# A change to a kernel

A Trainium2 kernel in raw Bass for eight cores. Each change is traced through the code before it is run; then its result is given, and at the end why.

## The reference

~~~python
import jax, jax.numpy as jnp
from jax import lax
import numpy as np
D_MODEL = 1024
BATCH = 4
SEQ = 4096
DEPTH = 1
DEC_BATCH = 16
DEC_SEQ = 16
PAST_LEN = 2048
CHUNK = 64
D_MIX = D_MODEL
D_POOL = D_MIX // 2
D_CONV = D_MIX - D_POOL
POOL_WINDOWS = (2, 4, 8, 16)
N_POOL_GROUPS = len(POOL_WINDOWS)
POOL_GROUP = D_POOL // N_POOL_GROUPS
POOL_STATE = max(POOL_WINDOWS) - 1
N_CONV_HEADS = 8
CONV_WIDTH = 3
CONV_STATE = CONV_WIDTH - 1
D_IN = D_POOL + 3 * D_CONV
N_MEM = 256
N_XHEADS = 4
XHEAD_DIM = D_MODEL // N_XHEADS
D_FF = 4 * D_MODEL
EPS = 1e-6
kernel_name = 'hybrid_pool_conv_stream_encoder_step'
def rmsnorm(x, g):
    x32 = x.astype(jnp.float32)
    y = x32 * lax.rsqrt(jnp.mean(jnp.square(x32), axis=-1, keepdims=True) + EPS)
    return (y * g.astype(jnp.float32)).astype(x.dtype)
def group_rmsnorm(y, g, n_groups):
    b, t, d = y.shape
    y32 = y.astype(jnp.float32).reshape(b, t, n_groups, d // n_groups)
    y32 = y32 * lax.rsqrt(jnp.mean(jnp.square(y32), axis=-1, keepdims=True) + EPS)
    return (y32.reshape(b, t, d) * g.astype(jnp.float32)).astype(y.dtype)
def pool_mix(u_ext, start_pos, w_pool, pool_scale):
    b, l, _ = u_ext.shape
    t = l - POOL_STATE
    u32 = u_ext.astype(jnp.float32)
    cs = jnp.cumsum(jnp.pad(u32, ((0, 0), (1, 0), (0, 0))), axis=1)
    pos = start_pos + jnp.arange(t, dtype=jnp.int32)
    lo = POOL_STATE + 1
    outs = []
    for gi, w in enumerate(POOL_WINDOWS):
        sl = slice(gi * POOL_GROUP, (gi + 1) * POOL_GROUP)
        win_sum = cs[:, lo:lo + t, sl] - cs[:, lo - w:lo - w + t, sl]
        cnt = jnp.minimum(pos + 1, w).astype(jnp.float32)[None, :, None]
        outs.append(win_sum / cnt - u32[:, POOL_STATE:, sl])
    pooled = jnp.stack(outs, axis=2)
    mapped = jnp.einsum('btgc,gcd->btgd', pooled, w_pool.astype(jnp.float32))
    return (mapped.reshape(b, t, D_POOL) * pool_scale.astype(jnp.float32)).astype(u_ext.dtype)
def conv_mix(bg, cg, h, conv_prev, w_conv):
    v = cg * h
    v_ext = jnp.concatenate([conv_prev.astype(v.dtype), v], axis=1)
    t = v.shape[1]
    z = sum(w_conv[k] * v_ext[:, k:k + t] for k in range(CONV_WIDTH))
    return bg * z, v_ext[:, -CONV_STATE:]
def memory_kv(mem, g_mem, w_k, w_v):
    m = rmsnorm(mem, g_mem)
    k = jnp.einsum('bmd,dhe->bmhe', m, w_k)
    v = jnp.einsum('bmd,dhe->bmhe', m, w_v)
    return k, v
def cross_attn(xn, mem_k, mem_v, w_q, w_co):
    q = jnp.einsum('btd,dhe->bthe', xn, w_q)
    s = jnp.einsum('bthe,bmhe->bhtm', q, mem_k).astype(jnp.float32) * (XHEAD_DIM ** -0.5)
    p = jax.nn.softmax(s, axis=-1).astype(mem_v.dtype)
    o = jnp.einsum('bhtm,bmhe->bthe', p, mem_v)
    return jnp.einsum('bthe,hed->btd', o, w_co)
def encoder_layer(x, pool_prev, conv_prev, start_pos, mem_k, mem_v,
                  g_mix_pre, w_in, w_pool, pool_scale, w_conv, g_pool_out, g_conv_out, w_out,
                  g_mix_post, g_x_pre, w_q, w_co, g_x_post, g_ff_pre, w_up, w_down, g_ff_post):
    xn = rmsnorm(x, g_mix_pre)
    proj = xn @ w_in
    u, bg, cg, h = jnp.split(proj, [D_POOL, D_POOL + D_CONV, D_POOL + 2 * D_CONV], axis=-1)
    u_ext = jnp.concatenate([pool_prev.astype(u.dtype), u], axis=1)
    y_pool = pool_mix(u_ext, start_pos, w_pool, pool_scale)
    y_conv, conv_state = conv_mix(bg, cg, h, conv_prev, w_conv)
    merged = jnp.concatenate([group_rmsnorm(y_pool, g_pool_out, N_POOL_GROUPS),
                              group_rmsnorm(y_conv, g_conv_out, N_CONV_HEADS)], axis=-1)
    x = x + rmsnorm(merged @ w_out, g_mix_post)
    x = x + rmsnorm(cross_attn(rmsnorm(x, g_x_pre), mem_k, mem_v, w_q, w_co), g_x_post)
    hid = jnp.square(jax.nn.relu(rmsnorm(x, g_ff_pre) @ w_up))
    x = x + rmsnorm(hid @ w_down, g_ff_post)
    return x, u_ext[:, -POOL_STATE:], conv_state
def setup_inputs(seed: int = 0) -> dict:
    key = jax.random.key(seed)
    ks = iter(jax.random.split(key, 40))
    def nrm(shape, scale):
        return jax.random.normal(next(ks), shape, jnp.float32) * scale
    def gain(shape):
        return 1.0 + nrm(shape, 0.05)
    L = DEPTH
    return {
        'x_prompt': nrm((BATCH, SEQ, D_MODEL), 1.0),
        'x_sample': nrm((DEC_BATCH, DEC_SEQ, D_MODEL), 1.0),
        'state_pool': nrm((L, DEC_BATCH, POOL_STATE, D_POOL), 1.0),
        'state_conv': nrm((L, DEC_BATCH, CONV_STATE, D_CONV), 1.0),
        'cache_mem_k': nrm((L, DEC_BATCH, N_MEM, N_XHEADS, XHEAD_DIM), 1.0),
        'cache_mem_v': nrm((L, DEC_BATCH, N_MEM, N_XHEADS, XHEAD_DIM), 1.0),
        'mem_prompt': nrm((BATCH, N_MEM, D_MODEL), 1.0),
        'g_mix_pre': gain((L, D_MODEL)),
        'w_in': nrm((L, D_MODEL, D_IN), D_MODEL ** -0.5),
        'w_pool': nrm((L, N_POOL_GROUPS, POOL_GROUP, POOL_GROUP), POOL_GROUP ** -0.5),
        'pool_scale': 0.5 + nrm((L, D_POOL), 0.1),
        'w_conv': nrm((L, CONV_WIDTH, D_CONV), CONV_WIDTH ** -0.5),
        'g_pool_out': gain((L, D_POOL)),
        'g_conv_out': gain((L, D_CONV)),
        'w_out': nrm((L, D_MIX, D_MODEL), D_MIX ** -0.5),
        'g_mix_post': gain((L, D_MODEL)),
        'g_mem': gain((L, D_MODEL)),
        'w_k': nrm((L, D_MODEL, N_XHEADS, XHEAD_DIM), D_MODEL ** -0.5),
        'w_v': nrm((L, D_MODEL, N_XHEADS, XHEAD_DIM), D_MODEL ** -0.5),
        'g_x_pre': gain((L, D_MODEL)),
        'w_q': nrm((L, D_MODEL, N_XHEADS, XHEAD_DIM), D_MODEL ** -0.5),
        'w_co': nrm((L, N_XHEADS, XHEAD_DIM, D_MODEL), D_MODEL ** -0.5),
        'g_x_post': gain((L, D_MODEL)),
        'g_ff_pre': gain((L, D_MODEL)),
        'w_up': nrm((L, D_MODEL, D_FF), D_MODEL ** -0.5),
        'w_down': nrm((L, D_FF, D_MODEL), D_FF ** -0.5),
        'g_ff_post': gain((L, D_MODEL)),
    }
def reference(x_prompt, x_sample, state_pool, state_conv, cache_mem_k, cache_mem_v, mem_prompt,
              g_mix_pre, w_in, w_pool, pool_scale, w_conv, g_pool_out, g_conv_out, w_out,
              g_mix_post, g_mem, w_k, w_v, g_x_pre, w_q, w_co, g_x_post,
              g_ff_pre, w_up, w_down, g_ff_post):
    yp, ys = x_prompt, x_sample
    bp = x_prompt.shape[0]
    pool_p, conv_p, mk_p, mv_p, pool_s, conv_s = [], [], [], [], [], []
    for l in range(DEPTH):
        lw = (g_mix_pre[l], w_in[l], w_pool[l], pool_scale[l], w_conv[l], g_pool_out[l],
              g_conv_out[l], w_out[l], g_mix_post[l], g_x_pre[l], w_q[l], w_co[l], g_x_post[l],
              g_ff_pre[l], w_up[l], w_down[l], g_ff_post[l])
        mk, mv = memory_kv(mem_prompt, g_mem[l], w_k[l], w_v[l])
        zero_pool = jnp.zeros((bp, POOL_STATE, D_POOL), yp.dtype)
        zero_conv = jnp.zeros((bp, CONV_STATE, D_CONV), yp.dtype)
        yp, sp, cp = encoder_layer(yp, zero_pool, zero_conv, 0, mk, mv, *lw)
        ys, ss, cs = encoder_layer(ys, state_pool[l], state_conv[l], PAST_LEN,
                                   cache_mem_k[l], cache_mem_v[l], *lw)
        pool_p.append(sp); conv_p.append(cp); mk_p.append(mk); mv_p.append(mv)
        pool_s.append(ss); conv_s.append(cs)
    return (yp, ys, jnp.stack(pool_p), jnp.stack(conv_p), jnp.stack(mk_p), jnp.stack(mv_p),
            jnp.stack(pool_s), jnp.stack(conv_s))
~~~

## The kernel

This version passes the check below. Parts that the changes do not touch are left out, as marked.

~~~python
import numpy as np
import concourse.bass as bass
import concourse.mybir as mybir
from concourse.bass_utils import run_bass_kernel_spmd
F32 = mybir.dt.float32
BF16 = mybir.dt.bfloat16
AF = mybir.ActivationFunctionType
ALU = mybir.AluOpType
_ESZ = {F32: 4, BF16: 2, mybir.dt.int32: 4, mybir.dt.uint8: 1}
def _esz(dt):
    return _ESZ[dt]
def ap_rects(ap):
    t = ap.tensor
    name = t.name
    esz = _esz(ap.dtype)
    a = list(ap.ap)
    off = int(ap.offset)
    space = str(t.space)
    if "DRAM" in space.upper() or "HBM" in space.upper():
        lo = off
        hi = off
        for st, cnt in a:
# ... lines 23 to 52 left out
        lo = c0
        hi = c0
# ... lines 55 to 65 left out
    for lo, hi in rs:
# ... lines 67 to 71 left out
def _ov(r, q):
    return r[0] < q[1] and q[0] < r[1] and r[2] < q[3] and q[2] < r[3]
def _covers(big, small):
    return big[0] <= small[0] and big[1] >= small[1] and big[2] <= small[2] and big[3] >= small[3]
# ... lines 76 to 78 left out
    def __init__(self, eng, fn, is_dma, name):
        self.eng = eng
        self.fn = fn
        self.is_dma = is_dma
        self.deps = {}
        self.needs_signal = False
        self.sigval = None
        self.sem = None
        self.semval = None
        self.name = name
# ... lines 89 to 106 left out
    def __init__(self, rect, writer, readers):
        self.rect = rect
        self.writer = writer
        self.readers = readers
class Prog:
    ENGS = ["pe", "act", "dve", "pool", "sp"]
    def __init__(self, nc, n_dma_sems=None):
        self.nc = nc
        self.ops = {e: [] for e in self.ENGS}
        self.state = {}
        self.n_dma_sems = n_dma_sems or {"sp": 20, "pool": 10, "act": 6}
        self.dma_rr = {e: 0 for e in self.ENGS}
        self.dma_last = {}
    def add(self, eng, fn, reads=(), writes=(), dma=False, name=""):
# ... lines 121 to 165 left out
    def emit(self, final_wait_eng="sp"):
# ... lines 167 to 191 left out
        for e in ("pe", "act", "dve", "pool"):
            esem[e] = stack.enter_context(nc.semaphore("s_" + e))
        dsem = {}
        for e, n in self.n_dma_sems.items():
            for s in range(n):
                if (e, s) in self.dma_last:
                    dsem[(e, s)] = stack.enter_context(nc.semaphore("d_%s_%d" % (e, s)))
        def run(e, eng):
            seen = {}
            for op in self.ops[e]:
                waits = {}
                for p in plan[op]:
# ... lines 204 to 210 left out
                    if seen.get(kk, 0) >= v:
                        continue
                    if kk not in waits or waits[kk][1] < v:
                        waits[kk] = (k, v)
                for kk, (k, v) in waits.items():
# ... lines 216 to 222 left out
            if e == final_wait_eng:
                for key, last in self.dma_last.items():
                    k = dsem[key]
                    if seen.get(id(k), 0) < last.semval:
                        eng.wait_ge(k, last.semval)
        with nc.Block() as block:
            @block.tensor
            def _(eng):
                run("pe", eng)
            @block.scalar
            def _(eng):
                run("act", eng)
            @block.vector
            def _(eng):
                run("dve", eng)
            @block.gpsimd
            def _(eng):
                run("pool", eng)
            @block.sync
            def _(eng):
                run("sp", eng)
        stack.close()
    def stats(self):
        return {e: len(self.ops[e]) for e in self.ENGS}
NCORES = 8
D = 1024
TP = 2048
EPS = 1e-6
RING = 6
XH = 16
NB = 8
XW = 16 + NB * 128 + 32
MW = NB * 128 + 32
UW = 16 + NB * 128 + 64
VW = 2 + NB * 128 + 36
A_TILES = [[(0, 272), (272, 656), (656, 1072)], [(16, 528), (528, 1040)]]
F_TILES = [[(16, 368), (368, 720), (720, 1072)], [(16, 528), (528, 1040)]]
Q_TILES = [F_TILES[0], [(16, 400), (400, 784), (784, 1040)]]
SMP = "s"
def _blocks():
    out = []
    for g in range(2):
        out += [("w_in", 0, 0), ("w_in", 0, 2), ("w_in", 0, 3), ("w_in", 0, 1), ("w_out", 0, 0), ("w_out", 0, 1)]
        out += [("w_q", 0, 0), ("w_q", 0, 1)]
        if g == 0:
            out += [("w_k", 0, 0), ("w_k", 0, 1), ("w_v", 0, 0), ("w_v", 0, 1)]
        out += [("w_co", 0, 0), ("w_co", 0, 1)]
        out += [("w_up", 0, c) for c in range(8)]
        out += [("w_down", q, h) for h in range(2) for q in range(4)]
    return out
def build_program():
    nc = bass.Bass("TRN2", target_bir_lowering=False)
    P = Prog(nc, n_dma_sems={"sp": 24, "pool": 12, "act": 2})
    def din(name, shape, dt=F32):
        return nc.dram_tensor(name, list(shape), dt, kind="ExternalInput")
    def dout(name, shape, dt=F32):
        return nc.dram_tensor(name, list(shape), dt, kind="ExternalOutput")
# ... lines 280 to 291 left out
    o_pool_p = dout("pool_p", [16, 512]); o_conv_p = dout("conv_p", [2, 512])
    o_mk = dout("mk", [128, D]); o_mv = dout("mv", [128, D])
    o_pool_s = dout("pool_s", [32, 512]); o_conv_s = dout("conv_s", [4, 512])
    kvsc = nc.dram_tensor("kvsc", [128, 4096], BF16, kind="Internal")
    def sb(name, shape, dt=F32):
        return nc.alloc_sbuf_tensor(name, list(shape), dt)
    X = sb("X", [128, (NB + 1) * D])
    stg = sb("stg", [128, 2 * D])
    xT = sb("xT", [128, 8 * XW], BF16)
    mg = sb("mg", [128, 9216], BF16)
# ... lines 302 to 313 left out
    hu = sb("hu", [128, 64]); hv = sb("hv", [128, 8])
    psum = nc.alloc_psum_tensor("psum", [128, 4096], F32)
    psumb = psum.bitcast(BF16)
    unb = un.bitcast(BF16)
    mgf = mg.bitcast(F32)
    stgb = stg.bitcast(BF16)
    def uf(off, n):
        return un[:, off // 4: off // 4 + n]
    def ub(off, n):
        return unb[:, off // 2: off // 2 + n]
# ... lines 324 to 327 left out
    def pick(ids):
        i = min(ids, key=lambda k: lru[k])
        lru_n[0] += 1
        lru[i] = lru_n[0]
        return i
    def bank():
        i = pick(bset[0])
        return psum[:, i * 512:(i + 1) * 512]
    def tbank():
        i = pick(tset[0])
        return psum[:, i * 512:(i + 1) * 512], psumb[:, i * 1024:(i + 1) * 1024]
    def pair():
        i = min((0, 2, 4), key=lambda k: max(lru[k], lru[k + 1]))
        lru_n[0] += 1
        lru[i] = lru[i + 1] = lru_n[0]
        return psum[:, i * 512:(i + 2) * 512]
    def mm(out, lhsT, rhs, start, stop):
        P.add("pe", lambda e: e.matmul(out, lhsT=lhsT, rhs=rhs, start=start, stop=stop),
              reads=[lhsT, rhs], writes=[out])
    def tr(out, in_, idn):
        P.add("pe", lambda e: e.transpose(out=out, in_=in_, identity=idn), reads=[in_, idn], writes=[out])
    def act(out, in_, func, scale=1.0, bias=None, accum=None):
        rd = [in_]
        wr = [out]
        kw = {}
        if bias is not None:
            kw["bias"] = bias
            rd.append(bias)
        if not isinstance(scale, float):
            rd.append(scale)
        if accum is not None:
            kw["accum_out"] = accum
            wr.append(accum)
        P.add("act", lambda e: e.activation(out=out, in_=in_, func=func, scale=scale, **kw), reads=rd, writes=wr)
    def tt(out, in0, in1, op):
        P.add("dve", lambda e: e.tensor_tensor(out=out, in0=in0, in1=in1, op=op), reads=[in0, in1], writes=[out])
    def ts(out, in0, s1, op0):
        rd = [in0] + ([] if isinstance(s1, float) else [s1])
        P.add("dve", lambda e: e.tensor_scalar(out=out, in0=in0, scalar1=s1, scalar2=None, op0=op0),
              reads=rd, writes=[out])
    def stt(out, in0, scalar, in1, op0, op1):
        rd = [in0, in1] + ([] if isinstance(scalar, float) else [scalar])
        P.add("dve", lambda e: e.scalar_tensor_tensor(out=out, in0=in0, scalar=scalar, in1=in1, op0=op0, op1=op1),
              reads=rd, writes=[out])
    def vcopy(out, in_):
        P.add("dve", lambda e: e.tensor_copy(out=out, in_=in_), reads=[in_], writes=[out])
    def vrecip(out, in_):
        P.add("dve", lambda e: e.reciprocal(out=out, in_=in_), reads=[in_], writes=[out])
    def vnegmax(out, in_):
        P.add("dve", lambda e: e.tensor_reduce(out=out, in_=in_, axis=mybir.AxisListType.X, op=ALU.max, negate=True),
              reads=[in_], writes=[out])
    def vmemset(ap, v):
        P.add("dve", lambda e: e.memset(ap, v), writes=[ap])
    def dma(q, out, in_, rd=True, wr=True):
        P.add(q, lambda e: e.dma_start(out=out, in_=in_), reads=[in_] if rd else [], writes=[out] if wr else [],
              dma=True)
# ... lines 384 to 386 left out
    due = []
    def later(n, fn):
        order[0] += 1
        due.append((now[0] + n + (0 if inside[0] else 1), order[0], fn))
    def tick():
        now[0] += 1
        inside[0] = True
        while True:
            ready = [d for d in due if d[0] <= now[0]]
            if not ready:
                break
            d = min(ready, key=lambda r: r[0:2])
            due.remove(d)
            d[2]()
        inside[0] = False
    def drain():
        while due:
            tick()
    seq = _blocks()
    class Stream:
        def __init__(self):
            self.issued = 0
            self.pos = 0
            self.avail = list(range(RING))
            self.slot_of = {}
            self.held = []
        def view(self, i):
            return ring[self.slot_of[i]][:, :].rearrange("p (kc n) -> p kc n", kc=8)
        def load_first(self):
            wn, r, c = seq[0]
            self.slot_of[0] = self.avail.pop(0)
            dst = self.view(0)
            for k in range(2):
                src = wd[wn][r * 1024 + k * 512:r * 1024 + (k + 1) * 512, c * 512:(c + 1) * 512].rearrange(
                    "(kc p) n -> p kc n", p=128)
                d = dst[:, k * 4:(k + 1) * 4, :]
                P.add("pool", lambda e, src=src, d=d: e.dma_start(out=d, in_=src), reads=[halo] if k == 0 else [],
                      writes=[d], dma=True)
            self.issued = 1
            return dst[:, 0:4, :]
        def load(self, after=None):
            while self.issued < len(seq) and self.avail:
                wn, r, c = seq[self.issued]
                self.slot_of[self.issued] = self.avail.pop(0)
                src = wd[wn][r * 1024:(r + 1) * 1024, c * 512:(c + 1) * 512].rearrange("(kc p) n -> p kc n", p=128)
                dst = self.view(self.issued)
                P.add("pool", lambda e, src=src, dst=dst: e.dma_start(out=dst, in_=src),
                      reads=[] if after is None else [after], writes=[dst], dma=True)
                self.issued += 1
        def next(self):
            i = self.pos
            self.pos += 1
            self.held.append(i)
            return self.view(i)
        def free(self, k=0):
            i = self.held.pop(k)
            self.avail.append(self.slot_of[i])
            self.load()
    stream = Stream()
    def rows(blk):
        return 32 if blk == SMP else 128
    def xcol(blk):
        return 16 + NB * 128 if blk == SMP else 16 + 128 * blk
    def Xs(blk):
        k = NB if blk == SMP else blk
        return X[0:rows(blk), k * D:(k + 1) * D]
    def stat(k, j, r):
        return st[0:r, k * 8 + j:k * 8 + j + 1]
    def skey(blk):
        return NB if blk == SMP else blk
    def rstd(ss, t, o, n):
        act(t, ss, AF.Ln, scale=1.0 / n, bias=epsb[0:t.shape[0], 0:1])
        act(o, t, AF.Exp, scale=-0.5)
    xs_rr = [0]
    def pre_a(Xap, r, key, on_act=False, xs=None):
        if xs is None:
            k = xs_rr[0] % 2
            xs_rr[0] += 1
            xs = xsb[0:r, k * D:(k + 1) * D]
        act(xs, Xap, AF.Square, accum=stat(key, 3, r))
        rstd(stat(key, 3, r), stat(key, 4, r), stat(key, 5, r), D)
        if on_act:
            act(xs, Xap, AF.Copy, scale=stat(key, 5, r))
        else:
            ts(xs, Xap, stat(key, 5, r), ALU.mult)
        return xs
    def pre_b(xs, r, gi, dst3):
        tb = tbank()[1]
        for c in range(8):
            tr(tb[:, c * 128:c * 128 + r], xs[:, c * 128:(c + 1) * 128], idb[0:r, 0:r])
        src = tb.rearrange("p (c t) -> p c t", c=8)[:, :, 0:r]
        gb = gcs[:, gi * 8:(gi + 1) * 8].unsqueeze(2).to_broadcast([128, 8, r])
        tt(dst3, src, gb, ALU.mult)
    xT3 = xT[:, :].rearrange("p (c t) -> p c t", c=8)
    mg3 = mg[:, 0:8 * MW].rearrange("p (c t) -> p c t", c=8)
    def proj(w, jj, lo, hi):
        out = bank()[:, 0:hi - lo]
        for kc in range(8):
            mm(out, w[:, kc, jj * 128:(jj + 1) * 128], xT3[:, kc, lo:hi], kc == 0, kc == 7)
        return out
    WCO = lambda k, cc: pvt[:, 4 + k * 4 + cc: 5 + k * 4 + cc]
    GCO = lambda cc: pvt[:, 20 + cc:21 + cc]
    def load_gp(n):
        dma("sp", gp[:, :], gd[n][0:1, :].broadcast_to([128, D]), rd=False)
    U_OFF = 0
    V_OFF = 4 * UW * 4
    P_OFF = V_OFF + 4 * VW * 4
    S_OFF = P_OFF + 4 * MW * 2
    SW = [464, 528]
    sA_OFF = S_OFF
    sB_OFF = [sA_OFF + 16 * w for w in SW]
    SQ_OFF = [sB_OFF[g] + 12 * SW[g] for g in range(2)]
    RF_OFF = [o + 3072 for o in SQ_OFF]
    U3 = uf(U_OFF, 4 * UW).rearrange("p (g t) -> p g t", g=4)
    V3 = uf(V_OFF, 4 * VW).rearrange("p (g t) -> p g t", g=4)
    Z3 = uf(U_OFF, 4 * MW).rearrange("p (g t) -> p g t", g=4)
    PL3 = ub(P_OFF, 4 * MW).rearrange("p (g t) -> p g t", g=4)
    US = lambda g, lo, hi: U3[:, g, 16 + NB * 128:UW].rearrange("p (b c) -> p b c", b=2)[:, :, lo:hi]
    VS = lambda g, lo, hi: V3[:, g, 2 + NB * 128:VW].rearrange("p (b c) -> p b c", b=2)[:, :, lo:hi]
    PEND = 16 + NB * 128
    def b2(ap):
        return ap.rearrange("p (b c) -> p b c", b=2)
    def ev_u(g, ps, lo, hi):
        h1 = min(hi, PEND)
        act(U3[:, g, lo:h1], ps[:, 0:h1 - lo], AF.Copy)
        if hi > PEND:
            act(US(g, 16, 32), b2(ps[:, PEND - lo:hi - lo]), AF.Copy)
    def ev_C(cc, ps, lo, hi):
        l1 = max(lo, 14)
        h1 = min(hi, PEND)
        act(V3[:, cc, l1 - 14:h1 - 14], ps[:, l1 - lo:h1 - lo], AF.Copy)
        if hi > PEND:
            act(VS(cc, 2, 18), b2(ps[:, PEND - lo:hi - lo]), AF.Copy)
    def ev_h(cc, ps, lo, hi):
        l1 = max(lo, 14)
        h1 = min(hi, PEND)
        v = V3[:, cc, l1 - 14:h1 - 14]
        tt(v, ps[:, l1 - lo:h1 - lo], v, ALU.mult)
        if hi > PEND:
            v = VS(cc, 2, 18)
            tt(v, b2(ps[:, PEND - lo:hi - lo]), v, ALU.mult)
    def pool_ops(grp, lo, hi):
        l1 = max(lo, 16)
        h1 = UW if hi > PEND else hi
        W = h1 - l1 + 16
        sA = uf(sA_OFF, 4 * W).rearrange("p (g t) -> p g t", g=4)
        sB = uf(sB_OFF[grp], 3 * W).rearrange("p (g t) -> p g t", g=3)
        u = U3[:, :, l1 - 16:h1]
        p1 = min(hi, PEND)
        n = p1 - l1
        cur = (sA[:, 0, :], sB[:, 0, :], sA[:, 2, :], sB[:, 2, :])
        def fin(g):
            w = 2 << g
            stt(PL3[:, g, l1 - 16:p1 - 16], cur[g][:, 16:16 + n], 1.0 / w, U3[:, g, l1:p1], ALU.mult, ALU.subtract)
            if grp == 0 and lo == 0:
                tmp = uf(RF_OFF[0], 16)
                tt(tmp, cur[g][:, 16:32], invcs[:, g * 16:(g + 1) * 16], ALU.mult)
                tt(PL3[:, g, 0:16], tmp, U3[:, g, 16:32], ALU.subtract)
            if hi > PEND:
                cs = b2(cur[g][:, 16 + n:W])[:, :, 16:32]
                stt(b2(PL3[:, g, NB * 128:MW]), cs, 1.0 / w, US(g, 16, 32), ALU.mult, ALU.subtract)
        return [lambda: tt(sA[:, :, 1:W], u[:, :, 1:W], u[:, :, 0:W - 1], ALU.add),
                lambda: fin(0),
                lambda: tt(sB[:, :, 3:W], sA[:, 1:4, 3:W], sA[:, 1:4, 1:W - 2], ALU.add),
                lambda: fin(1),
                lambda: tt(sA[:, 2:4, 7:W], sB[:, 1:3, 7:W], sB[:, 1:3, 3:W - 4], ALU.add),
                lambda: fin(2),
                lambda: tt(sB[:, 2, 15:W], sA[:, 3, 15:W], sA[:, 3, 7:W - 8], ALU.add),
                lambda: fin(3)]
    nrm_rr = [0]
    def norm_fin(grp, sq, n, wmat, cnt, src, scal, dst):
        k = nrm_rr[0] % 2
        o2 = tbank()[0][:, 0:n]
        mm(o2, wmat[:, :], sq, True, True)
        rf = uf(RF_OFF[grp] + 2048 * k, n)
        act(rf, o2, AF.Ln, scale=1.0 / cnt, bias=epsb[:, 0:1])
        act(rf, rf, AF.Exp, scale=-0.5)
        nrm_rr[0] += 1
        later(1, lambda: stt(dst, src, scal, rf, ALU.mult, ALU.mult))
    sq_rr = [0]
    def sq_slot(grp, n):
        k = sq_rr[0] % 3
        sq_rr[0] += 1
        return ub(SQ_OFF[grp] + 1024 * k, n)
    def pool_map(grp, g, lo, hi):
        l1 = max(lo, 16) - 16
        h1 = hi - 16
        n = h1 - l1
        out = bank()[:, 0:n]
        mm(out, wpool[:, g * 128:(g + 1) * 128], PL3[:, g, l1:h1], True, True)
        sq = sq_slot(grp, n)
        act(sq, out, AF.Square, scale=pvt[:, g:g + 1])
        later(1, lambda: norm_fin(grp, sq, n, ones, 128, out, psg[:, g:g + 1], mg3[:, g, l1:h1]))
    def conv_a(cc, lo, hi):
        l1 = max(lo, 16) - 16
        h1 = min(hi, PEND) - 16
        act(Z3[:, cc, l1:h1], V3[:, cc, l1:h1], AF.Copy, scale=WCO(0, cc))
        if hi > PEND:
            act(b2(Z3[:, cc, NB * 128:MW]), VS(cc, 0, 16), AF.Copy, scale=WCO(0, cc))
    def conv_b(cc, lo, hi):
        l1 = max(lo, 16) - 16
        h1 = min(hi, PEND) - 16
        z = Z3[:, cc, l1:h1]
        stt(z, V3[:, cc, l1 + 1:h1 + 1], WCO(1, cc), z, ALU.mult, ALU.add)
        stt(z, V3[:, cc, l1 + 2:h1 + 2], WCO(2, cc), z, ALU.mult, ALU.add)
        if hi > PEND:
            z = b2(Z3[:, cc, NB * 128:MW])
            stt(z, VS(cc, 1, 17), WCO(1, cc), z, ALU.mult, ALU.add)
            stt(z, VS(cc, 2, 18), WCO(2, cc), z, ALU.mult, ALU.add)
    def mix_B(grp, w, cc, lo, hi):
        lo = max(lo, 16)
        n = hi - lo
        ps = proj(w, cc, lo, hi)
        y = Z3[:, cc, lo - 16:hi - 16]
        tt(y, ps, y, ALU.mult)
        sq = sq_slot(grp, n)
        act(sq, y, AF.Square)
        later(2, lambda: norm_fin(grp, sq, n, bd64, 64, y, GCO(cc), mg3[:, 4 + cc, lo - 16:hi - 16]))
    def state_out(grp, src, n, dst):
        ms = uf(65536, 512)[0:n, :]
        tb = tbank()[0]
        for g in range(4):
            tr(tb[0:n, g * 128:(g + 1) * 128], src(g), idf[:, :])
        vcopy(ms, tb[0:n, :])
        dma("sp", dst, ms, wr=False)
    POOL_AT = [{(0, 2): 0, (1, 0): 1, (1, 1): 2}, {(0, 1): 0, (1, 0): 1}]
    MAP_AT = [{(1, 2): 0, (2, 0): 1, (2, 1): 2}, {(1, 0): 0, (2, 0): 1}]
    USs = U3[:, :, 16 + NB * 128:UW].rearrange("p g (b c) -> p g b c", b=2)
    VSs = V3[:, :, 2 + NB * 128:VW].rearrange("p g (b c) -> p g b c", b=2)
    def stage_A(grp, fill):
        tiles = A_TILES[grp]
        nt = len(tiles)
        poolq = []
        convq = []
        conv_left = set((cc, t) for t in range(nt) for cc in range(4))
        n_unit = 0
        def pool_some(n):
            for _ in range(n):
                if poolq:
                    poolq.pop(0)[1]()
        def conv_some():
            if convq:
                cc, t = convq.pop(0)
                conv_b(cc, *tiles[t])
                conv_left.discard((cc, t))
        def conv_start(cc, t):
            conv_a(cc, *tiles[t])
            convq.append((cc, t))
        for ph in range(4):
            w = stream.next()
            for t, (lo, hi) in enumerate(tiles):
                if (ph, t) in POOL_AT[grp]:
                    tp = POOL_AT[grp][(ph, t)]
                    poolq.extend((tp, f) for f in pool_ops(grp, *tiles[tp]))
                for jj in range(4):
                    if ph == 0:
                        ev_u(jj, proj(w, jj, lo, hi), lo, hi)
                    elif ph == 1:
                        ev_C(jj, proj(w, jj, lo, hi), lo, hi)
                    elif ph == 2:
                        ev_h(jj, proj(w, jj, lo, hi), lo, hi)
                        later(1, lambda jj=jj, t=t: conv_start(jj, t))
                    else:
                        while (jj, t) in conv_left:
                            conv_some()
                        mix_B(grp, w, jj, lo, hi)
                    if (ph, t) in MAP_AT[grp]:
                        tm = MAP_AT[grp][(ph, t)]
                        while any(q[0] <= tm for q in poolq):
                            pool_some(1)
                        pool_map(grp, jj, *tiles[tm])
                    fill(ph, t, jj)
                    tick()
                    pool_some(2 if ph == 0 or (ph, t) == (1, 0) else 1)
                    n_unit += 1
                    if (ph == 2 and t > 0 and n_unit % 4 != 2) or (ph == 3 and n_unit % 2 == 0):
                        conv_some()
                if ph == 1 and t == nt - 1:
                    while poolq:
                        pool_some(1)
                    vcopy(hu[:, :].rearrange("p (g c) -> p g c", g=4), U3[:, :, PEND - 16:PEND])
                    if grp == 0:
                        ut = mgf[:, 4224:4352]
                        vcopy(ut.rearrange("p (g b c) -> p g b c", g=4, b=2), USs[:, :, :, 16:32])
                        later(3, lambda ut=ut: state_out(grp, lambda g: ut[:, g * 32:(g + 1) * 32], 32, o_pool_s[:, :]))
                    else:
                        later(3, lambda: state_out(grp, lambda g: hu[:, g * 16:(g + 1) * 16], 16, o_pool_p[:, :]))
                if ph == 3 and t == 0:
                    if grp == 0:
                        vt = mgf[:, 4352:4368]
                        vcopy(hv[:, :].rearrange("p (g c) -> p g c", g=4), V3[:, :, NB * 128:NB * 128 + 2])
                        vcopy(vt.rearrange("p (g b c) -> p g b c", g=4, b=2), VSs[:, :, :, 16:18])
                        later(3, lambda vt=vt: state_out(grp, lambda g: vt[:, g * 4:(g + 1) * 4], 4, o_conv_s[:, :]))
                    else:
                        later(3, lambda: state_out(grp, lambda g: V3[:, g, NB * 128:NB * 128 + 2], 2, o_conv_p[:, :]))
            stream.free()
        assert not convq and not conv_left and not poolq
    o_rr = [0]
    aq = []
    def weave():
        if aq:
            attn_half(*aq.pop(0))
    def out_block(blk, ws, gi, pre=True):
        r = rows(blk)
        c0 = xcol(blk) - 16
        ps = pair()[0:r, :]
        key = skey(blk)
        for h in range(2):
            for kc in range(8):
                mm(ps[:, h * 512:(h + 1) * 512], mg3[:, kc, c0:c0 + r], ws[h][:, kc, :], kc == 0, kc == 7)
            if h == 0:
                weave()
                tick()
        par = o_rr[0] % 2 == 0
        k = o_rr[0] % 2
        o_rr[0] += 1
        O = stg[0:r, k * D:(k + 1) * D]
        junk = stgb[0:r, k * 2 * D:k * 2 * D + D]
        act(junk, ps, AF.Square, accum=stat(key, 0, r))
        rstd(stat(key, 0, r), stat(key, 1, r), stat(key, 2, r), D)
        tt(O, ps, gp[0:r, :], ALU.mult)
        xb = Xs(blk)
        stt(xb, O, stat(key, 2, r), xb, ALU.mult, ALU.add)
        def p2():
            xs = pre_a(xb, r, key, par)
            later(3, lambda: pre_b(xs, r, gi, xT3[:, :, c0 + 16:c0 + 16 + r]))
        later(2, p2)
        weave()
        tick()
    Q_OFF = 0
    PT_OFF = 16896
    PB_OFF = PT_OFF + 16384
    KVP_OFF = PB_OFF + 4096
    KVS_OFF = KVP_OFF + 8192
    MT_OFF = 63488
# ... lines 722 to 728 left out
    KO = uf(PT_OFF + 8192, 1024)
    VO = uf(PT_OFF + 12288, 1024)
    mT3 = ub(MT_OFF, 2048).rearrange("p (c t) -> p c t", c=8)
    PT3 = [ub(PT_OFF + 8192 * k, 4096).rearrange("p (c t) -> p c t", c=8) for k in range(2)]
    def q_unit(w, half, jj, lo, hi):
        ps = proj(w, jj, lo, hi)
        act(qT3[:, half * 4 + jj, lo - 16:hi - 16], ps, AF.Copy, scale=0.0625)
# ... lines 736 to 763 left out
            def s3():
                vrecip(rd, den)
                for h in range(2):
                    ph = pb[:, h * 256:(h + 1) * 256]
                    ts(ph, ph, rd[:, h:h + 1], ALU.mult)
                def s4():
                    tb = tbank()[1]
                    for c in range(4):
                        tr(tb[:, c * r:(c + 1) * r], pb[:, c * 128:(c + 1) * 128], idb[0:r, 0:r])
                    vcopy(dst, tb[:, 0:4 * r].rearrange("p (c t) -> p c t", c=4))
                    later(1, lambda: attn_done.add((key, hp)))
                later(1, s4)
# ... lines 776 to 779 left out
        for jj in range(4):
# ... lines 781 to 792 left out
    def pv_sample():
        for s in range(2):
            out = bank()[:, 0:128]
            for j in range(8):
                for mc in range(2):
                    mm(out[:, j * 16:(j + 1) * 16], vS_s[s][:, mc * D + j * 128:mc * D + (j + 1) * 128],
                       PTS3[:, (j // 2) * 2 + mc, 16 * s:16 * s + 16], mc == 0, mc == 1)
            c0 = NB * 128 + 16 * s
            vcopy(mg3[:, :, c0:c0 + 16], out.rearrange("p (j t) -> p j t", j=8))
    def pv_ready():
        for t in range(2):
            for hp in range(2):
                if (t, hp) not in pv_done and all((b, hp) in attn_done for b in range(4 * t, 4 * t + 4)):
                    pv_group(t, hp)
    def pv_need(t):
        while not ((t, 0) in pv_done and (t, 1) in pv_done):
            weave()
            tick()
            pv_ready()
    def ck_unit(i):
        b, mc = i // 2, i % 2
        tb = tbank()[1]
        for j in range(8):
            tr(tb[:, j * 128:(j + 1) * 128], ckb[b][:, mc * D + j * 128:mc * D + (j + 1) * 128], idb[:, :])
        vcopy(kT_s[b].rearrange("p (j m) -> p j m", j=8)[:, :, mc * 128:(mc + 1) * 128],
              tb.rearrange("p (j m) -> p j m", j=8))
# ... lines 819 to 857 left out
        tiles = Q_TILES[grp]
# ... lines 859 to 861 left out
        for t, (lo, hi) in enumerate(tiles):
# ... lines 863 to 900 left out
    def up_unit(w, c, jj, lo, hi):
        ps = proj(w, jj, lo, hi)
        h = hid3[:, c * 4 + jj, lo - 16:hi - 16]
        act(h, ps, AF.Relu)
        tt(h, h, h, ALU.mult)
    def stage_up(grp):
        tiles = F_TILES[grp]
        nt = len(tiles)
# ... lines 909 to 923 left out
    def obuf(blk):
        k = skey(blk)
        return mgf[0:rows(blk), k * 512:(k + 1) * 512]
# ... lines 927 to 961 left out
    def smp_sum(grp, h):
        out = bank()[0:32, :]
        mm(out, psel[:, 0:32], smx, True, True)
        down_evac(grp, h, SMP, out)
    def down_evac(grp, h, b, ps):
        r = rows(b)
        key = skey(b)
        if h == 0:
            O = obuf(b)
# ... lines 971 to 975 left out
        O = stg[0:r, k * D:k * D + 512]
        act(O, ps, AF.Square, accum=stat(key, 7, r))
        act(stat(key, 0, r), stat(key, 6, r), AF.Identity, bias=stat(key, 7, r))
# ... lines 979 to 981 left out
        def fin():
            stt(xb[:, 0:512], obuf(b), stat(key, 2, r), xb[:, 0:512], ALU.mult, ALU.add)
            stt(xb[:, 512:1024], O, stat(key, 2, r), xb[:, 512:1024], ALU.mult, ALU.add)
            if b == SMP:
                dma("sp", ysm[:, :], xb, wr=False)
            else:
                r0 = (grp * NB + b) * 128
                dma("sp", yp[r0:r0 + 128, :], xb, wr=False)
        fin()
    def xrow(grp, b):
        r0 = (grp * NB + b) * 128
        return xp[r0:r0 + 128, :]
    halo = stg[0:16, 0:D]
    memx = [KO, VO]
    xs_pro = [ub(P_OFF + 2048 * i, 1024) for i in range(4)]
# ... lines 997 to 1006 left out
    for b in (3, 4):
        dma("sp", Xs(b), xrow(0, b), rd=False)
    dma("sp", pvt[:, :], pvec[:, :], rd=False)
    dma("sp", invcs[:, :], invc[:, :], rd=False)
    for b in (5, 6, 7):
# ... lines 1012 to 1016 left out
    stream.load(after=Xs(4))
# ... lines 1018 to 1025 left out
    dma("sp", scT, sconv.rearrange("b r c -> (b r) c"), rd=False)
    vcopy(idb[:, :], idf[:, :])
    tt(psel[:, 0:32], idf[:, 0:32], idf[:, 32:64], ALU.add)
    tt(psel[:, 0:32], psel[:, 0:32], idf[:, 64:96], ALU.add)
    tt(psel[:, 0:32], psel[:, 0:32], idf[:, 96:128], ALU.add)
    pre_q = [(halo, 16, 9, 0, xT3[:, :, 0:16])]
    for b in (0, 1, 2, 3, 4, 5, 6, 7, SMP):
        pre_q.append((Xs(b), rows(b), skey(b), 0, xT3[:, :, xcol(b):xcol(b) + rows(b)]))
    pre_open = []
    pre_n = [0]
    pre_k = [0]
    def pre_ahead(n):
        while len(pre_open) < n and pre_q:
            xap, r, key, gi, dst = pre_q.pop(0)
            xs = xs_pro[pre_k[0] % 4][0:r, :]
            pre_k[0] += 1
            pre_open.append((pre_a(xap, r, key, pre_k[0] % 2 == 1 and pre_k[0] > 3, xs), r, gi, dst))
    def pre_step():
        pre_ahead(1)
        xs, r, gi, dst = pre_open.pop(0)
        pre_b(xs, r, gi, dst)
    pre_ahead(2)
    pre_step()
    pre_step()
    pre_ahead(1)
    pre_step()
    def states_in():
        tb = tbank()[0]
        for g in range(4):
            tr(tb[:, g * 32:(g + 1) * 32], stT[:, g * 128:(g + 1) * 128], idf[0:32, 0:32])
            tr(tb[:, 128 + g * 4:132 + g * 4], scT[:, g * 128:(g + 1) * 128], idf[0:4, 0:4])
        vcopy(USs[:, :, :, 0:16], tb[:, 0:128].rearrange("p (g b c) -> p g b c", g=4, b=2))
        vcopy(VSs[:, :, :, 0:2], tb[:, 128:144].rearrange("p (g b c) -> p g b c", g=4, b=2))
    def fill0(phase, t, jj):
        if phase == 0 and t == 0:
            if jj in (0, 2):
                pre_ahead(1 + jj // 2)
            elif jj == 3:
                for _ in range(3):
                    pre_step()
                    pre_ahead(2)
        elif phase == 0 and t == 1:
            pre_step()
            pre_ahead(2)
        elif phase == 0 and jj == 1:
            states_in()
        elif phase == 0 and jj == 3:
            tt(psg[:, :], pvt[:, 0:4], pvt[:, 16:20], ALU.mult)
        elif phase == 2 and t == 0 and jj == 0:
            load_gp("g_mix_post")
    def fill1(phase, t, jj):
        if (phase, t, jj) == (2, 0, 0):
            for b in range(NB):
                dma("sp", Xs(b), xrow(1, b), rd=False)
    mem_xs = [None, None]
    def mem_step(u):
        if u < 2:
            mem_xs[u] = pre_a(memx[u], 128, 10 + u, False, xs_mem[u])
        elif u in (4, 5):
            mc = u - 4
            pre_b(mem_xs[mc], 128, 3, mT3[:, :, mc * 128:(mc + 1) * 128])
    def hook0(h, n):
        if h:
            return
        if n == 0:
            for j in range(2):
                dma("sp", stg[:, j * D:(j + 1) * D], xrow(1, j), rd=False)
        j = n // 4
        if j < NB and n % 4 == 1:
            sl = stg[:, (j % 2) * D:(j % 2 + 1) * D]
            xs = pre_a(sl, 128, 12 + j % 2)
            if j + 2 < NB:
                dma("sp", sl, xrow(1, j + 2), rd=False)
            later(2, lambda: pre_b(xs, 128, 0, xT3[:, :, xcol(j):xcol(j) + 128]))
    def cache_loads():
        for mc in range(2):
            dma("sp", memx[mc], mem[mc * 128:(mc + 1) * 128, :], rd=False)
        for b in range(2):
            P.add("pool", lambda e, b=b: e.dma_start(out=ckb[b].rearrange("p (mc n) -> p mc n", mc=2),
                                                     in_=ck[b].rearrange("(mc p) n -> p mc n", p=128)),
                  writes=[ckb[b]], dma=True)
            P.add("pool", lambda e, b=b: e.dma_start(out=vS_s[b].rearrange("p (mc n) -> p mc n", mc=2),
                                                     in_=cv[b].rearrange("(mc p) n -> p mc n", p=128)),
                  writes=[vS_s[b]], dma=True)
    for grp in range(2):
# ... lines 1111 to 1132 left out
_CACHE = {}
def _get_program():
    if "nc" not in _CACHE:
        _CACHE["nc"], _CACHE["P"] = build_program()
    return _CACHE["nc"]
def kernel(x_prompt, x_sample, state_pool, state_conv, cache_mem_k, cache_mem_v, mem_prompt,
# ... lines 1139 to 1178 left out
    R = res.results
# ... lines 1180 to 1197 left out
~~~

## The check

Each version is built for the chip and then run in the instruction-level simulator with its race detector on. The run must end, and the outputs must be finite and agree with the reference within bounds. A version can fail by a data race, a semaphore race, a deadlock, NaN or inf, wrong values, a read of memory that it has not written, or a refusal by the build. The simulator fills memory that was never written with NaN and refuses most reads of bytes that still belong to an earlier tile.

## Change 1, to the kernel above

~~~diff
--- before.py
+++ after.py
@@ -255,7 +255,11 @@
 MW = NB * 128 + 32
 UW = 16 + NB * 128 + 64
 VW = 2 + NB * 128 + 36
-A_TILES = [[(0, 272), (272, 656), (656, 1072)], [(16, 528), (528, 1040)]]
+U_TILES = [[(0, 272), (272, 528), (528, 784), (784, 1072)], [(16, 528), (528, 1040)]]
+A_TILES = [[(14, 368), (368, 720), (720, 1072)], [(16, 528), (528, 1040)]]
+P_TILES = [[(0, 528), (528, 1072)], [(16, 528), (528, 1040)]]
+P_AT = [(12, 16), (4, 8)]
+MAP_FROM = [[(1, 8), (2, 3), (2, 7)], [(1, 4), (2, 2)]]
 F_TILES = [[(16, 368), (368, 720), (720, 1072)], [(16, 528), (528, 1040)]]
 Q_TILES = [F_TILES[0], [(16, 400), (400, 784), (784, 1040)]]
 SMP = "s"
@@ -492,7 +496,7 @@
     V_OFF = 4 * UW * 4
     P_OFF = V_OFF + 4 * VW * 4
     S_OFF = P_OFF + 4 * MW * 2
-    SW = [464, 528]
+    SW = [592, 528]
     sA_OFF = S_OFF
     sB_OFF = [sA_OFF + 16 * w for w in SW]
     SQ_OFF = [sB_OFF[g] + 12 * SW[g] for g in range(2)]
@@ -577,22 +581,16 @@
         sq = sq_slot(grp, n)
         act(sq, out, AF.Square, scale=pvt[:, g:g + 1])
         later(1, lambda: norm_fin(grp, sq, n, ones, 128, out, psg[:, g:g + 1], mg3[:, g, l1:h1]))
-    def conv_a(cc, lo, hi):
-        l1 = max(lo, 16) - 16
-        h1 = min(hi, PEND) - 16
-        act(Z3[:, cc, l1:h1], V3[:, cc, l1:h1], AF.Copy, scale=WCO(0, cc))
-        if hi > PEND:
+    def conv_a(grp, cc):
+        act(Z3[:, cc, 0:NB * 128], V3[:, cc, 0:NB * 128], AF.Copy, scale=WCO(0, cc))
+        if grp == 0:
             act(b2(Z3[:, cc, NB * 128:MW]), VS(cc, 0, 16), AF.Copy, scale=WCO(0, cc))
-    def conv_b(cc, lo, hi):
-        l1 = max(lo, 16) - 16
-        h1 = min(hi, PEND) - 16
-        z = Z3[:, cc, l1:h1]
-        stt(z, V3[:, cc, l1 + 1:h1 + 1], WCO(1, cc), z, ALU.mult, ALU.add)
-        stt(z, V3[:, cc, l1 + 2:h1 + 2], WCO(2, cc), z, ALU.mult, ALU.add)
-        if hi > PEND:
+    def conv_b(grp, cc, k):
+        z = Z3[:, cc, 0:NB * 128]
+        stt(z, V3[:, cc, k:k + NB * 128], WCO(k, cc), z, ALU.mult, ALU.add)
+        if grp == 0:
             z = b2(Z3[:, cc, NB * 128:MW])
-            stt(z, VS(cc, 1, 17), WCO(1, cc), z, ALU.mult, ALU.add)
-            stt(z, VS(cc, 2, 18), WCO(2, cc), z, ALU.mult, ALU.add)
+            stt(z, VS(cc, k, k + 16), WCO(k, cc), z, ALU.mult, ALU.add)
     def mix_B(grp, w, cc, lo, hi):
         lo = max(lo, 16)
         n = hi - lo
@@ -603,75 +601,76 @@
         act(sq, y, AF.Square)
         later(2, lambda: norm_fin(grp, sq, n, bd64, 64, y, GCO(cc), mg3[:, 4 + cc, lo - 16:hi - 16]))
     def state_out(grp, src, n, dst):
-        ms = uf(65536, 512)[0:n, :]
+        ms = stg[0:n, D:D + 512]
         tb = tbank()[0]
         for g in range(4):
             tr(tb[0:n, g * 128:(g + 1) * 128], src(g), idf[:, :])
         vcopy(ms, tb[0:n, :])
         dma("sp", dst, ms, wr=False)
-    POOL_AT = [{(0, 2): 0, (1, 0): 1, (1, 1): 2}, {(0, 1): 0, (1, 0): 1}]
-    MAP_AT = [{(1, 2): 0, (2, 0): 1, (2, 1): 2}, {(1, 0): 0, (2, 0): 1}]
     USs = U3[:, :, 16 + NB * 128:UW].rearrange("p g (b c) -> p g b c", b=2)
     VSs = V3[:, :, 2 + NB * 128:VW].rearrange("p g (b c) -> p g b c", b=2)
+    def phase_units(grp, ph):
+        nt = len(A_TILES[grp])
+        if ph == 0:
+            return [(jj, tile) for tile in U_TILES[grp] for jj in range(4)]
+        if ph == 1:
+            return [(jj, A_TILES[grp][t]) for t in range(nt) for jj in range(4)]
+        if ph == 2:
+            return [(jj, A_TILES[grp][t]) for jj in range(4) for t in range(nt)]
+        if nt == 2:
+            return [(jj, A_TILES[grp][t]) for t in range(nt) for jj in range(4)]
+        return [(j2 + jj, A_TILES[grp][t]) for j2 in (0, 2) for t in range(nt) for jj in range(2)]
     def stage_A(grp, fill):
         tiles = A_TILES[grp]
-        nt = len(tiles)
         poolq = []
         convq = []
-        conv_left = set((cc, t) for t in range(nt) for cc in range(4))
-        n_unit = 0
+        conv_done = [0] * 4
+        maps = {}
+        for tm, (ph, n) in enumerate(MAP_FROM[grp]):
+            for g in range(4):
+                maps[(ph, n + g)] = (g, tm)
         def pool_some(n):
             for _ in range(n):
                 if poolq:
                     poolq.pop(0)[1]()
         def conv_some():
             if convq:
-                cc, t = convq.pop(0)
-                conv_b(cc, *tiles[t])
-                conv_left.discard((cc, t))
-        def conv_start(cc, t):
-            conv_a(cc, *tiles[t])
-            convq.append((cc, t))
+                cc, k = convq.pop(0)
+                conv_b(grp, cc, k)
+                conv_done[cc] += 1
+        def conv_start(cc):
+            conv_a(grp, cc)
+            convq.extend([(cc, 1), (cc, 2)])
+        n_all = 0
         for ph in range(4):
             w = stream.next()
-            for t, (lo, hi) in enumerate(tiles):
-                if (ph, t) in POOL_AT[grp]:
-                    tp = POOL_AT[grp][(ph, t)]
-                    poolq.extend((tp, f) for f in pool_ops(grp, *tiles[tp]))
-                for jj in range(4):
-                    if ph == 0:
-                        ev_u(jj, proj(w, jj, lo, hi), lo, hi)
-                    elif ph == 1:
-                        ev_C(jj, proj(w, jj, lo, hi), lo, hi)
-                    elif ph == 2:
-                        ev_h(jj, proj(w, jj, lo, hi), lo, hi)
-                        later(1, lambda jj=jj, t=t: conv_start(jj, t))
-                    else:
-                        while (jj, t) in conv_left:
-                            conv_some()
-                        mix_B(grp, w, jj, lo, hi)
-                    if (ph, t) in MAP_AT[grp]:
-                        tm = MAP_AT[grp][(ph, t)]
-                        while any(q[0] <= tm for q in poolq):
-                            pool_some(1)
-                        pool_map(grp, jj, *tiles[tm])
-                    fill(ph, t, jj)
-                    tick()
-                    pool_some(2 if ph == 0 or (ph, t) == (1, 0) else 1)
-                    n_unit += 1
-                    if (ph == 2 and t > 0 and n_unit % 4 != 2) or (ph == 3 and n_unit % 2 == 0):
+            units = phase_units(grp, ph)
+            for n, (jj, (lo, hi)) in enumerate(units):
+                if n_all in P_AT[grp]:
+                    k = P_AT[grp].index(n_all)
+                    poolq.extend((P_TILES[grp][k][0], f) for f in pool_ops(grp, *P_TILES[grp][k]))
+                if ph == 0:
+                    ev_u(jj, proj(w, jj, lo, hi), lo, hi)
+                elif ph == 1:
+                    ev_C(jj, proj(w, jj, lo, hi), lo, hi)
+                elif ph == 2:
+                    ev_h(jj, proj(w, jj, lo, hi), lo, hi)
+                    if (lo, hi) == tiles[-1]:
+                        later(1, lambda jj=jj: conv_start(jj))
+                else:
+                    while conv_done[jj] < 2:
                         conv_some()
-                if ph == 1 and t == nt - 1:
-                    while poolq:
+                    mix_B(grp, w, jj, lo, hi)
+                if (ph, n) in maps:
+                    g, tm = maps[(ph, n)]
+                    while any(q[0] < tiles[tm][1] for q in poolq):
                         pool_some(1)
-                    vcopy(hu[:, :].rearrange("p (g c) -> p g c", g=4), U3[:, :, PEND - 16:PEND])
-                    if grp == 0:
-                        ut = mgf[:, 4224:4352]
-                        vcopy(ut.rearrange("p (g b c) -> p g b c", g=4, b=2), USs[:, :, :, 16:32])
-                        later(3, lambda ut=ut: state_out(grp, lambda g: ut[:, g * 32:(g + 1) * 32], 32, o_pool_s[:, :]))
-                    else:
-                        later(3, lambda: state_out(grp, lambda g: hu[:, g * 16:(g + 1) * 16], 16, o_pool_p[:, :]))
-                if ph == 3 and t == 0:
+                    pool_map(grp, g, *tiles[tm])
+                fill(ph, n, len(units))
+                tick()
+                pool_some(2 if ph == 0 else 1)
+                conv_some()
+                if ph == 3 and n == 3:
                     if grp == 0:
                         vt = mgf[:, 4352:4368]
                         vcopy(hv[:, :].rearrange("p (g c) -> p g c", g=4), V3[:, :, NB * 128:NB * 128 + 2])
@@ -679,8 +678,19 @@
                         later(3, lambda vt=vt: state_out(grp, lambda g: vt[:, g * 4:(g + 1) * 4], 4, o_conv_s[:, :]))
                     else:
                         later(3, lambda: state_out(grp, lambda g: V3[:, g, NB * 128:NB * 128 + 2], 2, o_conv_p[:, :]))
+                n_all += 1
+            if ph == 1:
+                while poolq:
+                    pool_some(1)
+                vcopy(hu[:, :].rearrange("p (g c) -> p g c", g=4), U3[:, :, PEND - 16:PEND])
+                if grp == 0:
+                    ut = mgf[:, 4224:4352]
+                    vcopy(ut.rearrange("p (g b c) -> p g b c", g=4, b=2), USs[:, :, :, 16:32])
+                    later(3, lambda ut=ut: state_out(grp, lambda g: ut[:, g * 32:(g + 1) * 32], 32, o_pool_s[:, :]))
+                else:
+                    later(3, lambda: state_out(grp, lambda g: hu[:, g * 16:(g + 1) * 16], 16, o_pool_p[:, :]))
             stream.free()
-        assert not convq and not conv_left and not poolq
+        assert not convq and not poolq
     o_rr = [0]
     aq = []
     def weave():
@@ -1031,24 +1041,21 @@
     pre_q = [(halo, 16, 9, 0, xT3[:, :, 0:16])]
     for b in (0, 1, 2, 3, 4, 5, 6, 7, SMP):
         pre_q.append((Xs(b), rows(b), skey(b), 0, xT3[:, :, xcol(b):xcol(b) + rows(b)]))
-    pre_open = []
-    pre_n = [0]
-    pre_k = [0]
-    def pre_ahead(n):
-        while len(pre_open) < n and pre_q:
-            xap, r, key, gi, dst = pre_q.pop(0)
-            xs = xs_pro[pre_k[0] % 4][0:r, :]
-            pre_k[0] += 1
-            pre_open.append((pre_a(xap, r, key, pre_k[0] % 2 == 1 and pre_k[0] > 3, xs), r, gi, dst))
-    def pre_step():
-        pre_ahead(1)
-        xs, r, gi, dst = pre_open.pop(0)
-        pre_b(xs, r, gi, dst)
-    pre_ahead(2)
-    pre_step()
-    pre_step()
-    pre_ahead(1)
-    pre_step()
+    pre_xs = [xs_pro[k % 4][0:q[1], :] for k, q in enumerate(pre_q)]
+    def chain_a(k):
+        xap, r, key, gi, dst = pre_q[k]
+        act(pre_xs[k], xap, AF.Square, accum=stat(key, 3, r))
+        rstd(stat(key, 3, r), stat(key, 4, r), stat(key, 5, r), D)
+    def chain_b(k):
+        xap, r, key, gi, dst = pre_q[k]
+        ts(pre_xs[k], xap, stat(key, 5, r), ALU.mult)
+        pre_b(pre_xs[k], r, gi, dst)
+    for k, f in ((0, chain_a), (1, chain_a), (0, chain_b), (2, chain_a), (1, chain_b), (2, chain_b)):
+        f(k)
+    CHAIN = {0: [(3, chain_a)], 2: [(4, chain_a)],
+             3: [(3, chain_b), (4, chain_b), (5, chain_a), (6, chain_a)],
+             4: [(7, chain_a)], 5: [(5, chain_b)], 6: [(8, chain_a)], 7: [(6, chain_b)],
+             8: [(9, chain_a)], 9: [(7, chain_b)], 10: [(8, chain_b)], 11: [(9, chain_b)]}
     def states_in():
         tb = tbank()[0]
         for g in range(4):
@@ -1056,25 +1063,18 @@
             tr(tb[:, 128 + g * 4:132 + g * 4], scT[:, g * 128:(g + 1) * 128], idf[0:4, 0:4])
         vcopy(USs[:, :, :, 0:16], tb[:, 0:128].rearrange("p (g b c) -> p g b c", g=4, b=2))
         vcopy(VSs[:, :, :, 0:2], tb[:, 128:144].rearrange("p (g b c) -> p g b c", g=4, b=2))
-    def fill0(phase, t, jj):
-        if phase == 0 and t == 0:
-            if jj in (0, 2):
-                pre_ahead(1 + jj // 2)
-            elif jj == 3:
-                for _ in range(3):
-                    pre_step()
-                    pre_ahead(2)
-        elif phase == 0 and t == 1:
-            pre_step()
-            pre_ahead(2)
-        elif phase == 0 and jj == 1:
-            states_in()
-        elif phase == 0 and jj == 3:
-            tt(psg[:, :], pvt[:, 0:4], pvt[:, 16:20], ALU.mult)
-        elif phase == 2 and t == 0 and jj == 0:
+    def fill0(phase, n, total):
+        if phase == 0:
+            for k, f in CHAIN.get(n, []):
+                f(k)
+            if n == 13:
+                states_in()
+            elif n == 15:
+                tt(psg[:, :], pvt[:, 0:4], pvt[:, 16:20], ALU.mult)
+        elif phase == 2 and n == 0:
             load_gp("g_mix_post")
-    def fill1(phase, t, jj):
-        if (phase, t, jj) == (2, 0, 0):
+    def fill1(phase, n, total):
+        if (phase, n) == (2, 0):
             for b in range(NB):
                 dma("sp", Xs(b), xrow(1, b), rd=False)
     mem_xs = [None, None]
~~~

### Trace

**Step 1. Hunks in order.**
- Constants: `U_TILES`, `P_TILES`, `P_AT` and `MAP_FROM` are new. `A_TILES[0]` becomes (14,368), (368,720), (720,1072).
- `SW[0]` goes from 464 to 592, which moves group 0's `sB`, `SQ` and `RF` inside `un`.
- `conv_a` and `conv_b` work on whole channels of `Z3`/`V3`, with one tap per call.
- `state_out` stages in `stg[0:n, D:D + 512]`.
- `phase_units` and the rewritten `stage_A` change the unit order, pool queue, maps and conv queue.
- The prologue becomes `chain_a`/`chain_b` with the table `CHAIN`. `fill0` and `fill1` take `(phase, n, total)`.

**Step 2. Scratch layout in bytes.** `V_OFF` = 4·1104·4 = 17664, `P_OFF` = 17664 + 16992 = 34656, and `S_OFF` = 34656 + 8448 = 43104. Group 0 then has `sB` at 52576, `SQ` at 59680, and `RF` at 62752, ending at 66848. The old `state_out` buffer spanned 65536–67584, so `un` has at least 67584 bytes, and `MT_OFF` + 4096 gives the same end. The new `RF` fits. It would have met the old `ms`, and `ms = stg[0:n, D:D + 512]` removes that overlap. Group 1 ends at 65056, as before.

**Step 3. Does `SW` cover the pool widths?** Tile (0,528) gives l1 = 16 and W = 528. Tile (528,1072) gives h1 = `UW` = 1104 and W = 592, exactly `SW[0]`. Group 1 has 528 for both. In the sample part n = 512 and columns 528:592 hold 64 elements, which `b2` splits as 2×32. `PL3` is written over 0:512, 512:1024 and 1024:1056, so no hole remains.

**Step 4. Prologue against projection.** `xT` columns are halo 0:16, then block b at 16+128b. Entries 0, 1, 2 finish before stage A, covering 0:272 for units 0–3. At n=3 `(3, chain_b), (4, chain_b)` fill 272:528 for units 4–7. Entries 5 and 6 finish at n=5 and n=7, giving 528:784 before unit 8. Entries 7, 8, 9 finish at n=9, 10, 11, giving 784:1072 before unit 12. Each `chain_a` comes earlier: 5 and 6 at n=3, 7 at 4, 8 at 6, 9 at 8.

**Step 5. Can four `xs_pro` slots lose a value?** `chain_a` writes only the junk square there; the needed statistic lies in `stat(key, …)`, with distinct keys 9, 0–8. `chain_b` writes the slot and immediately transposes it. Thus `chain_a(7)` into slot 3 at n=4 follows `chain_b(3)`, and other overlaps destroy only junk. `PL3` shares these bytes, but its first write comes after unit 12, after `chain_b(9)` in program order.

**Step 6. Pool queue, group 0.** Phase 0 has 16 units. At n_all=12 the first tile reads U up to 528, evacuated by unit 7. Four calls of `pool_some(2)` run its eight operations. At n_all=16 the second tile reads U up to 1104; `ev_u` finished at unit 15 and `states_in` wrote the sample history at n=13. Its eight operations run at units 16–23. The shared `sA`/`sB` are therefore used by one tile at a time. `tmp` in `RF` precedes the first norm.

**Step 7. Pool queue, group 1, and maps.** P tiles start at n_all 4 and 8, each after the four units that write its columns. Group 0 maps run at (1,8–11), (2,3–6), (2,7–10). For tm=0 the bound is 368, covered by `PL3` 0:512; for tm=1 and 2 the queue was emptied at the end of phase 1. Group 1 maps are at (1,4–7) and (2,2–5). All keys exist, since phase 2 has 12 and 8 units. `psg` is made at phase 0, n=15, before its first use.

**Step 8. Does `Z3` overwrite live U?** `Z3` occupies bytes 0–16896 of U's area. The first `conv_a` comes in phase 2. The end of phase 1 empties `poolq` and copies `hu` and `ut`, and the delayed `state_out` reads those copies. U is dead by then. `Z3` also ends below `V_OFF`.

**Step 9. Conv data.** `ev_C` on (14,368) writes V 0:354, then 354:706, then 706:1026 plus the sample part. `ev_h` covers the same ranges. Taps read V[k:k+1024], ending at 1026, and `VS(cc, k, k + 16)` stays inside 18 columns. VS columns 0:2 come from `states_in`. Group 1's columns 0:2 depend on left-out lines that use `hv`; its copy is still made in phase 3.

**Step 10. Can `while conv_done[jj] < 2` spin for ever?** `later(1, …)` called outside `tick` falls due on the next unit's tick. Group 0: channel 0 ends at n=2, starts at tick 3, and its taps run at 3 and 4. Channels 1 and 2 start at 6 and 9. Channel 3 starts at phase 3's tick 0, with taps at n=0 and 1; its first `mix_B` is n=7. Group 1: channel 3 also starts at tick 0, with taps at 0 and 1, and is needed at n=3. Channels 0–2 start at ticks 2, 4 and 6 of phase 2. The loop never meets an empty queue.

**Step 11. Rotating buffers.** A `mix_B` square from unit n is read at tick n+2, while slots n+1 and n+2 are the other two of three. `RF` alternates and each value is consumed one tick later. A map's PSUM bank waits from unit n to tick n+2 with two banks taken per unit, the same density as the passing version's map windows. Tiles are at most 354 columns in group 0 and 512 in group 1, within a bank; the Trainium skill's PSUM page puts that limit at 512 fp32.

**Step 12. New phase 3 order and the merge buffer.** Group 0 ends with units (2,t1), (3,t1), (2,t2), (3,t2). Their final `stt` falls at ticks 11, 12, 13, 14, counting on from the last phase. Output block 0 needs columns 0:128, finished at tick 10. Block 2 reaches past 352 and needs tick 12; with two ticks per `out_block`, it starts after tick 15. Ascending block order is assumed, as the calling lines are left out.

**Step 13. `stg` and operands.** `stg` rows 0:n, floats 1024:1536 lie inside 2048. The halo uses the other half. `vcopy` PSUM to SBUF as fp32 is legal, and DMA reads SBUF only, which respects the rule in the Trainium skill's PSUM page that DMA cannot touch PSUM. Reads and writes are declared through `vcopy` and `dma`, so reuse of `stg` enters the dependency record; `add` and `ap_rects` are partly left out. In phase 3, `vt` and `hv` copy V after all of `ev_h`.

**Step 14. Remaining unseen places.** The locations of `stT` and `scT`, and the schedule of `mem_step` and `cache_loads`, are left out. The larger `sA` and the moved `RF` could matter only there; `RF` now shares 63488–66848 with `mT3`, whose write is at steps 4 and 5 of the memory work, while the last `rf` read is at tick 14. Nothing printed shows a clash.

**Step 15. Weighing.** No printed line leads to a failure. The riskiest new access is whole-channel `conv_a` into U's bytes, closed by `while poolq: pool_some(1)` and the `hu`/`ut` copies at the end of phase 1. The forecast is a pass, with residual doubt from the unseen aliases.

Verdict before the run: it passes the check (chance of passing: 80 in 100).

### Result

The version passed the check. It also gave the right result on a Trainium2 chip.

## Why change 1 passed

A near version produced NaN or inf:

~~~text
NonfiniteError: mg has 37 nan elements, 0.225830078125%
~~~

From that version to this one:

~~~diff
--- before.py
+++ after.py
@@ -618,4 +618,6 @@
         if ph == 2:
             return [(jj, A_TILES[grp][t]) for jj in range(4) for t in range(nt)]
+        if nt == 2:
+            return [(jj, A_TILES[grp][t]) for t in range(nt) for jj in range(4)]
         return [(j2 + jj, A_TILES[grp][t]) for j2 in (0, 2) for t in range(nt) for jj in range(2)]
     def stage_A(grp, fill):
~~~

The delicate place is the end of phase 3, where `out_block` reads `mg3` right behind the last `mix_B` units. `mix_B` at unit n calls `later(2, ...)`, so `norm_fin` runs in tick n+2 and its `stt` into `mg3` in tick n+3. The code records dependencies in the order operations are added, so a late `stt` becomes a write after the read, and no race is reported.

For group 1 the line `if nt == 2:` with its return puts all four channels of the first tile at n=0 to 3. The last `stt` for columns 0:512 is in tick 6, before phase 3 ends with tick 7. The second tile's writes end in tick 10, while block 4 reads only after tick 15, with blocks in ascending order (the calling loop is left out).

Without the line, unit 5 is channel 3 of the first tile. Its `stt` falls in tick 8, but block 0's first eight matmuls are added before tick 8 and read chunk 7 as it stood. The message fits: 37 elements at 0.225830078125% make 16384 = 128·128, one `lhsT` block of `mg`. The stale bytes are likely group 0's fp32 `obuf` data read as bf16. Group 0 needs no such branch: unit 7 is finished in tick 10 of phase 3's ticks 0 to 11.

The trace in hindsight. The forecast was right. Step 12 came nearest: it counts ticks from `mix_B` to the first `out_block`, and its group 0 numbers recount correctly (10 for block 0, 12 for block 2, read after 15). It never makes the count for group 1, the group whose order the `nt == 2` line decides: 6 against the first read after tick 7. Steps 9, 12, 13 and 14 lean on left-out lines: who restores `V3` columns 0:2 from `hv`, the block order, the dependency record, and when `mT3` is written over `RF`. The clean run settles these doubts for the simulator, and the separate chip result reports right values there.

To carry over. When a change reorders units whose results are written some ticks later by `later`, count for each group and tile the tick of the last delayed write against the tick before which the next stage's first read is added, since a dependency record built in program order will not flag a read placed too early.
